# A change to a kernel

A Trainium2 kernel in Tile for eight cores. Each change is traced through the code before it is run; then its result is given, and at the end why.

## The inputs

From the reference program:

~~~python
D_MODEL = 1024
BATCH = 1
SEQ = 2048
DEPTH = 1
GLA_HEADS = 4
GLA_DK = 64
GLA_DV = 128
GLA_QK_WIDTH = GLA_HEADS * GLA_DK
GLA_WIDTH = GLA_HEADS * GLA_DV
GATE_RANK = 16
GATE_NORMALIZER = 16.0
CHUNK = 64
CONV_WIDTH = D_MODEL // 2
CONV_GROUPS = 8
CONV_K = 3
MIX_WIDTH = GLA_WIDTH + CONV_WIDTH
D_FF = int(math.ceil(8 * D_MODEL / 3 / 256) * 256)
NORM_EPS = 1e-6
COL_Q = GLA_QK_WIDTH
COL_K = GLA_QK_WIDTH
COL_V = GLA_WIDTH
COL_G = GLA_WIDTH
COL_A = GATE_RANK
COL_CB = CONV_WIDTH
COL_CC = CONV_WIDTH
COL_CH = CONV_WIDTH
IN_COLS = COL_Q + COL_K + COL_V + COL_G + COL_A + COL_CB + COL_CC + COL_CH
kernel_name = "hymba_gla_shortconv_block"
_drawn_inputs = setup_float32
def setup_float32(seed: int = 0) -> dict:
    key = jax.random.key(0)
    ks = jax.random.split(key, 16)
    f32 = jnp.float32
    n = lambda k, shape, scale: (jax.random.normal(k, shape, f32) * scale)
    return {
        "x": n(ks[0], (BATCH, SEQ, D_MODEL), 1.0),
        "norm1_g": 1.0 + n(ks[1], (DEPTH, D_MODEL), 0.02),
        "w_in": n(ks[2], (DEPTH, D_MODEL, IN_COLS), D_MODEL ** -0.5),
        "w_gate_up": n(ks[3], (DEPTH, GATE_RANK, GLA_QK_WIDTH), GATE_RANK ** -0.5),
        "b_gate": n(ks[4], (DEPTH, GLA_QK_WIDTH), 0.01),
        "gla_norm_g": 1.0 + n(ks[5], (DEPTH, GLA_DV), 0.02),
        "conv_w": n(ks[6], (DEPTH, CONV_K, CONV_WIDTH), CONV_K ** -0.5),
        "w_out": n(ks[7], (DEPTH, MIX_WIDTH, D_MODEL), MIX_WIDTH ** -0.5),
        "norm2_g": 1.0 + n(ks[8], (DEPTH, D_MODEL), 0.02),
        "w_ffn_gate": n(ks[9], (DEPTH, D_MODEL, D_FF), D_MODEL ** -0.5),
        "w_ffn_up": n(ks[10], (DEPTH, D_MODEL, D_FF), D_MODEL ** -0.5),
        "w_ffn_down": n(ks[11], (DEPTH, D_FF, D_MODEL), D_FF ** -0.5),
        "norm_f_g": 1.0 + n(ks[12], (D_MODEL,), 0.02),
    }
def setup_float32(seed=0):
    import zlib
    import numpy as np
    out = dict(_drawn_inputs(seed))
    spreads = {}
    factors = {'b_gate': 8.0, 'gla_norm_g': 6.834, 'norm2_g': 4.98, 'norm_f_g': 2.887}
    for name, (base, spread) in spreads.items():
        noise = np.random.default_rng([zlib.crc32(name.encode()), seed]).standard_normal(out[name].shape)
        drawn = base * np.exp(spread * noise) if base else spread * noise
        out[name] = __import__('jax').numpy.asarray(drawn.astype(out[name].dtype))
    for name, factor in factors.items():
        out[name] = (out[name] * factor).astype(out[name].dtype)
    return out
def setup_inputs():
    return {k: jnp.asarray(v).astype(jnp.bfloat16) for k, v in setup_float32(0).items()}
~~~

## The kernel

This version passes the check below.

~~~python
import numpy as np
import concourse.bass as bass
from concourse import mybir
from concourse.libnrt import PhysicalAddress
from concourse.replica_groups import get_dma_mask_from_physical, logical_to_physical_core_id
BF = mybir.dt.bfloat16
F32 = mybir.dt.float32
ACT = mybir.ActivationFunctionType
ALU = mybir.AluOpType
ENG = mybir.EngineType
D = 1024
FF = 2816
NB = FF // 128
EPS = 1e-6
CQ, CK, CV, CG, CA, CB, CC, CH = 0, 256, 512, 1024, 1536, 1552, 2064, 2576
GROUPS = [list(range(8))]
def input_shard_spec():
    return {}
def kernel(tc, ins, outs):
    with tc.sbuf_pool(name="P", bufs=1) as P, tc.sbuf_pool(name="F", bufs=1) as F, tc.sbuf_pool(
        name="W", bufs=1
    ) as W, tc.psum_pool(name="acc", bufs=4) as PA, tc.psum_pool(name="tp", bufs=2) as PT, tc.psum_pool(
        name="oo", bufs=1
    ) as PO, tc.manual_schedule(engines={ENG.PE, ENG.DVE, ENG.Activation, ENG.Pool, ENG.SP}):
        build(tc, ins, outs, P, F, W, PA, PT, PO)
def build(tc, ins, outs, P, F, W, PA, PT, PO):
    nc = tc.nc
    V, S, G, PE = nc.vector, nc.scalar, nc.gpsimd, nc.tensor
    out = outs[0]
    x = ins["x"]
    w_in, w_out = ins["w_in"][0], ins["w_out"][0]
    w_g, w_u, w_d = ins["w_ffn_gate"][0], ins["w_ffn_up"][0], ins["w_ffn_down"][0]
    SYNC = mybir.DependencyInfo(mybir.DependencyClass.Sync, mybir.DependencyReason.DATA)
    tab = np.zeros((8, 128, 17), np.float32)
    for r in range(8):
        tab[r, :, 0:8] = (np.arange(8) < r).astype(np.float32)
        tab[r, :, 8:16] = np.where(np.arange(8) < r, 0.0, -1e30)
        tab[r, :, 16] = float(r > 0)
    table = nc.inline_tensor(tab, name="rank_table")
    xs = [P.tile([128, D], BF, name=f"x{t}") for t in range(2)]
    xh = F.tile([2, D], BF, name="xh", offset=6144)
    rk = P.tile([128, 17], F32, name="rk")
    off = 0
    def wt(shape, name, dt=BF, at=None):
        nonlocal off
        n = int(np.prod(shape[1:])) * mybir.dt.size(dt)
        o = off if at is None else at
        t = W.tile(shape, dt, name=name, offset=o)
        if at is None:
            off += (n + 63) // 64 * 64
        return t
    held_behind = []
    def load(t, in_, eng=nc.sync):
        d = eng.dma_start(out=t, in_=in_)
        for b in held_behind:
            tc.add_manual_dep(d.ins, b.ins.name, SYNC, reason="exchange_first")
    wi = w_in.rearrange("(o p) c -> p o c", p=128)
    win = {}
    for name, c0, n in [
        ("A", CA, 16), ("K", CK, 256), ("V", CV, 512), ("Q", CQ, 256),
        ("CH", CH, 512), ("CC", CC, 512), ("CB", CB, 512), ("G", CG, 512),
    ]:
        win[name] = (wt([128, 8, n], f"w{name}"), wi[:, :, c0 : c0 + n])
    def load_half(name, hf, eng=nc.sync):
        o = slice(4 * hf, 4 * hf + 4)
        load(win[name][0][:, o, :], win[name][1][:, o, :], eng)
    load_half("K", 0, S)
    pid = nc.sync.partition_id()
    for t in range(2):
        nc.sync.dma_start(out=xs[t][:], in_=x[0, bass.ds(pid * 256 + t * 128, 128), :])
    load_half("K", 1)
    load(win["A"][0][:], win["A"][1])
    hoff = (pid * 256 + 2046) % 2048
    nc.sync.dma_start(out=xh[:], in_=x[0, bass.ds(hoff, 2), :])
    nc.sync.dma_start(out=rk[:], in_=table[bass.ds(pid, 1), :, :].rearrange("o p c -> (o p) c"))
    for hf in range(2):
        load_half("V", hf)
    for name in ("Q", "CH", "CC"):
        load(win[name][0][:], win[name][1])
    wA, wK, wV, wQ, wCH, wCC, wCB, wG = (win[n][0] for n in ("A", "K", "V", "Q", "CH", "CC", "CB", "G"))
    rows1 = P.tile([8, 128], BF, name="rows1")
    rows = P.tile([23, 128], BF, name="rows")
    wup = P.tile([16, 256], BF, name="wup")
    gf = P.tile([128, D], BF, name="gf")
    ident = P.tile([128, 128], BF, name="ident")
    cmf = P.tile([128, 128], F32, name="cmf", tag="oj")
    causal = P.tile([128, 128], mybir.dt.uint16, name="causal")
    warm = P.tile([128, 128], BF, name="warm")
    one = P.tile([128, 1], F32, name="one")
    rst = P.tile([128, 2, 8], F32, name="rst")
    qz = P.tile([128, 2, 2, 256], BF, name="qz")
    pT = [P.tile([128, 4, 128], BF, name=f"pT{c}") for c in range(2)]
    V.memset(warm[:], 0.0)
    V.memset(ident[:], 0.0)
    V.memset(cmf[:], 1.0)
    V.memset(one[:], 1.0)
    mhalf = P.tile([128, 4], F32, name="mhalf")
    V.memset(mhalf[:], -0.5)
    V.memset(rst[:], 1.0)
    V.memset(rst[:, 1, 0:1], 0.0)
    V.memset(qz[:], 0.0)
    for c in range(2):
        V.memset(pT[c][:], 0.0)
    G.dma_start(out=rows1[:], in_=ins["norm1_g"][0].rearrange("(o p) -> o p", p=128))
    G.affine_select(
        out=ident[:], in_=ident[:], pattern=[[-1, 128]], compare_op=ALU.not_equal, fill=1.0, base=0, channel_multiplier=1
    )
    G.dma_start(out=rows[8:10, :], in_=ins["b_gate"][0].rearrange("(o p) -> o p", p=128))
    G.dma_start(out=wup[:], in_=ins["w_gate_up"][0])
    G.dma_start(out=rows[0:8, :], in_=ins["norm2_g"][0].rearrange("(o p) -> o p", p=128))
    G.dma_start(out=rows[10:22, :], in_=ins["conv_w"][0].rearrange("j (o p) -> (j o) p", p=128))
    G.dma_start(out=rows[22:23, :], in_=ins["gla_norm_g"][:, :])
    tiny = P.tile([128, 3], F32, name="tiny")
    S.activation(tiny[:, 0:1], warm[:, 0:1], ACT.Softplus)
    wp = PA.tile([128, 128], F32, name="acc")
    for _ in range(33):
        PE.matmul(wp[:], warm[:], warm[:], start=True, stop=True)
    njunk = [0]
    def junk_():
        njunk[0] += 1
        return P.tile([128, D], BF, name=f"junk{njunk[0]}", tag="junk")
    def rstd(r, ss, extra=EPS, ps0=0):
        n, w = ss.shape[0], ss.shape[-1]
        if extra:
            G.tensor_scalar(r, ss, extra, None, ALU.add)
            ss = r
        G.tensor_tensor(r, ss, mhalf[ps0 : ps0 + n, 0:w], ALU.pow)
    def sq_acc(src, acc, n, ps=128, ds_=slice(0, D)):
        S.activation(junk_()[0:ps, ds_], src, ACT.Square, scale=float(n) ** -0.5, accum_out=acc)
    hps = []
    def evac(dst, c0, pa, pb, g):
        cols = slice(c0, c0 + 128)
        V.tensor_tensor(dst[:, 0:5, cols], pa[:], g[:, 0:5].unsqueeze(2).to_broadcast([128, 5, 128]), ALU.mult)
        for o in range(5, 8):
            S.activation(dst[:, o, cols], pb[:, o - 5, :], ACT.Copy, scale=g[:, o : o + 1])
    def evac8(dst, src, g, c0, n, lo, nd, hi):
        if nd > lo:
            V.tensor_tensor(
                dst[:, lo:nd, c0 : c0 + n],
                src[:, lo:nd, 0:n],
                g[:, lo:nd].unsqueeze(2).to_broadcast([128, nd - lo, n]),
                ALU.mult,
            )
        for o in range(nd, hi):
            S.activation(dst[:, o, c0 : c0 + n], src[:, o, 0:n], ACT.Copy, scale=g[:, o : o + 1])
    hT = P.tile([128, 8, 258], BF, name="hT", tag="hT")
    ssn = P.tile([128, 5], F32, name="ssn")
    msn = P.tile([128, 3], F32, name="msn")
    rsn = P.tile([128, 2], F32, name="rsn")
    rso = P.tile([128, 2], F32, name="rso")
    r2 = P.tile([128, 3], F32, name="r2")
    r2b = P.tile([128, 3, 2], BF, name="r2b")
    g1p = PT.tile([128, 8], BF, name="tp")
    PE.transpose(g1p[:], rows1[:], ident[0:8, 0:8])
    g1 = P.tile([128, 8], F32, name="g1")
    V.tensor_copy(g1[:], g1p[:])
    HF = D // 2
    dj = [P.tile([128, D], BF, name=f"sqs_{t}", tag=f"h{t}") for t in range(2)]
    def ssq(t):
        sq_acc(xs[t][:, 0:HF], ssn[:, 2 * t : 2 * t + 1], D, 128, slice(0, HF))
        V.tensor_tensor_reduce(
            dj[t][:, 0:HF], xs[t][:, HF:D], xs[t][:, HF:D], 1.0 / D, 0.0, ALU.mult, ALU.add, ssn[:, 2 * t + 1 : 2 * t + 2]
        )
        G.tensor_scalar(msn[:, t : t + 1], ssn[:, 2 * t : 2 * t + 1], ssn[:, 2 * t + 1 : 2 * t + 2], EPS, ALU.add, ALU.add)
        rstd(rsn[:, t : t + 1], msn[:, t : t + 1], 0.0)
    for t in range(2):
        hpa = PT.tile([128, 5, 128], BF, name="tp")
        hpb = PA.tile([128, 3, 128], BF, name="acc")
        for o in (5, 6, 7, 4, 0, 1, 2, 3):
            PE.transpose(hpb[:, o - 5, :] if o >= 5 else hpa[:, o, :], xs[t][:, o * 128 : (o + 1) * 128], ident[:])
        hps.append((hpa, hpb))
    for t in range(2):
        ssq(t)
        evac(hT, 2 + t * 128, *hps[t], g1)
    sq_acc(xh[:], ssn[0:2, 4:5], D, 2)
    G.affine_select(
        out=cmf[:], in_=cmf[:], pattern=[[1, 128]], compare_op=ALU.is_ge, fill=0.0, base=0, channel_multiplier=-1
    )
    G.dma_start(out=gf[:], in_=ins["norm_f_g"][:].partition_broadcast(128))
    def mm_T(dst, w, c0, m, lo=2, hi=258):
        for o in range(8):
            PE.matmul(dst, w[:, o, c0 : c0 + m], hT[:, o, lo:hi], start=(o == 0), stop=(o == 7))
    def mm_tok(dst, w, t):
        for o in range(8):
            PE.matmul(dst, hT[:, o, 2 + t * 128 : 130 + t * 128], w[:, o, :], start=(o == 0), stop=(o == 7))
    kp = PA.tile([128, 2, 256], F32, name="acc")
    ap_ = PA.tile([128, 2, 16], F32, name="acc")
    atok = P.tile([128, 2, 16], BF, name="atok")
    def half(dst, w, c0, m, t):
        cols = slice(t * 128, (t + 1) * 128)
        mm_T(dst[:, cols], w, c0, m, 2 + t * 128, 130 + t * 128)
    def a_mm(t):
        mm_tok(ap_[:, t, :], wA, t)
        V.tensor_scalar(atok[:, t, :], ap_[:, t, :], rsn[:, t : t + 1], None, ALU.mult)
    atp = PT.tile([16, 2, 128], BF, name="tp")
    half(kp[:, 0, :], wK, 0, 128, 0)
    half(kp[:, 1, :], wK, 128, 128, 0)
    a_mm(0)
    a_mm(1)
    half(kp[:, 0, :], wK, 0, 128, 1)
    for t in range(2):
        PE.transpose(atp[:, t, :], atok[:, t, :], ident[:])
    aT = P.tile([16, 256], BF, name="aT")
    V.tensor_copy(aT[:].rearrange("p (t n) -> p t n", t=2), atp[:])
    svp = PT.tile([128, 23], BF, name="tp")
    PE.transpose(svp[:], rows[:], ident[0:23, 0:23])
    sv = P.tile([128, 23], F32, name="sv")
    V.tensor_copy(sv[:], svp[:])
    g2, gg = sv[:, 0:8], sv[:, 22:23]
    nbg = P.tile([128, 2], F32, name="nbg")
    V.tensor_scalar(nbg[:], sv[:, 8:10], -1.0, None, ALU.mult)
    half(kp[:, 1, :], wK, 128, 128, 1)
    zp = PA.tile([128, 2, 256], F32, name="acc")
    for p in range(2):
        PE.matmul(zp[:, p, :], wup[:, p * 128 : (p + 1) * 128], aT[:], start=True, stop=True)
    v = P.tile([128, 2, 512], BF, name="v")
    vps = []
    def value_mm(t, lo, hi):
        if lo == 0:
            vps.append(PA.tile([128, 512], F32, name="acc"))
        for o in range(lo, hi):
            PE.matmul(
                vps[t][:], hT[:, o, 2 + t * 128 : 130 + t * 128], wV[:, o, :], start=(o == 0), stop=(o == 7)
            )
    value_mm(0, 0, 8)
    hph = PT.tile([128, 8, 2], BF, name="tp")
    for o in range(8):
        PE.transpose(hph[:, o, :], xh[:, o * 128 : (o + 1) * 128], ident[0:2, 0:2])
    V.reciprocal(r2[:, 0:2], msn[:, 0:2])
    V.tensor_copy(r2b[:, 0:2, 0], r2[:, 0:2])
    V.tensor_tensor(r2b[:, 0:2, 1], r2[:, 0:2], r2b[:, 0:2, 0], ALU.subtract)
    G.tensor_scalar(msn[0:2, 2:3], ssn[0:2, 4:5], EPS, None, ALU.add)
    G.tensor_scalar(rso[:], rsn[:], 128.0**-0.5, None, ALU.mult)
    V.reciprocal(r2[0:2, 2:3], msn[0:2, 2:3])
    V.tensor_tensor(r2[0:2, 2:3], r2[0:2, 2:3], rk[0:2, 16:17], ALU.mult)
    V.tensor_copy(r2b[0:2, 2, 0:1], r2[0:2, 2:3])
    V.tensor_tensor(r2b[0:2, 2, 1:2], r2[0:2, 2:3], r2b[0:2, 2, 0:1], ALU.subtract)
    rp = PA.tile([128, 258], F32, name="acc")
    for c0, n, t in ((0, 2, 2), (2, 128, 0), (130, 128, 1)):
        for i in range(2):
            PE.matmul(
                rp[:, c0 : c0 + n],
                r2b[0:n, t, i : i + 1].to_broadcast([n, 128]),
                ident[0:n, 0:n],
                start=(i == 0),
                stop=(i == 1),
            )
    value_mm(1, 0, 4)
    L = F.tile([128, 2, 256], F32, name="L", offset=0)
    B = F.tile([128, 2, 256], F32, name="B", offset=2048)
    Bc = F.tile([128, 2, 256], F32, name="Bc", offset=4096)
    E1 = F.tile([128, 2, 256], F32, name="E1", offset=6144)
    E2 = F.tile([128, 2, 256], F32, name="E2", offset=8192)
    for p in range(2):
        S.activation(L[:, p, :], zp[:, p, :], ACT.Softplus, bias=nbg[:, p : p + 1], scale=-1.0)
    S.activation(tiny[:, 1:2], L[:, 1, 0:1], ACT.Exp, scale=-1.0)
    snd = P.tile([128, 260], BF, name="snd")
    for p in range(2):
        V.tensor_tensor_scan(
            B[:, p, :], one[:].to_broadcast([128, 256]), L[:, p, :], 0.0, ALU.mult, ALU.add
        )
        for c in range(2):
            s = slice(c * 128, (c + 1) * 128)
            V.tensor_scalar(Bc[:, p, s], B[:, p, s], B[:, p, c * 128 + 63 : c * 128 + 64], None, ALU.subtract)
    S.activation(E2[:], Bc[:], ACT.Exp, scale=1.0 / 16)
    S.activation(v[:, 0, :], vps[0][:], ACT.Copy, scale=r2[:, 0:1])
    kT = P.tile([128, 2, 256], BF, name="kT")
    V.tensor_tensor(kT[:], kp[:], E2[:], ALU.mult)
    R2 = P.tile([128, 258], F32, name="R2")
    V.tensor_copy(R2[:], rp[:])
    evac8(hT, hph, g1, 0, 2, 0, 8, 8)
    V.tensor_copy(causal[:], cmf[:])
    df = P.tile([128, 4, 2], F32, name="df")
    ex = P.tile([128, 4, 2], F32, name="ex")
    et = P.tile([128, 2, 2], F32, name="et")
    V.tensor_copy(df[:, 0, :], Bc[:, :, 127])
    V.tensor_copy(df[:, 1, :], Bc[:, :, 255])
    V.tensor_copy(df[:, 2, :], B[:, :, 63])
    V.tensor_tensor(df[:, 3, :], B[:, :, 191], B[:, :, 127], ALU.subtract)
    V.tensor_copy(snd[:, 256:258], B[:, :, 255])
    V.tensor_tensor(snd[:, 258:260], B[:, :, 255], snd[:, 256:258], ALU.subtract)
    S.activation(ex[:], df[:], ACT.Exp, scale=-1.0 / 16)
    V.tensor_tensor(et[:, 0, :], ex[:, 0, :], ex[:, 2, :], ALU.mult)
    V.tensor_tensor(et[:, 1, :], ex[:, 1, :], ex[:, 3, :], ALU.mult)
    ktp = PT.tile([128, 2, 2, 128], BF, name="tp")
    ktok = P.tile([128, 2, 2, 128], BF, name="ktok")
    for c in range(2):
        for p in range(2):
            PE.transpose(ktp[:, c, p, :], kT[:, p, c * 128 : (c + 1) * 128], ident[:])
    S.copy(ktok[:], ktp[:])
    value_mm(1, 4, 8)
    S.activation(v[:, 1, :], vps[1][:], ACT.Copy, scale=r2[:, 1:2])
    qp = PA.tile([128, 2, 256], F32, name="acc")
    chs, us = [], []
    def conv_h(ct):
        hp_ = PA.tile([128, 258], F32, name="acc")
        mm_T(hp_[:], wCH, ct * 128, 128, 0, 258)
        t = P.tile([128, 258], BF, name=f"chs{ct}")
        S.copy(t[:], hp_[:])
        G.tensor_tensor(t[:], t[:], R2[:], ALU.mult)
        chs.append(t)
    KV = P.tile([128, 2, 2, 128], F32, name="KV")
    for c in range(2):
        if c == 1:
            mm_T(qp[:, 0, :], wQ, 0, 128)
        tp_ = PA.tile([128, 2, 256], F32, name="acc")
        for p in range(2):
            PE.matmul(tp_[:, p, :], ktok[:, c, p, :], v[:, c, p * 256 : (p + 1) * 256], start=True, stop=True)
        for p in range(2):
            for hh in range(2):
                s = slice(hh * 64, hh * 64 + 64)
                src = tp_[s, p, hh * 128 : hh * 128 + 128]
                if c == 0:
                    S.activation(KV[s, c, p, :], src, ACT.Copy, scale=ex[s, c, p : p + 1])
                else:
                    V.tensor_scalar(KV[s, c, p, :], src, ex[s, c, p : p + 1], None, ALU.mult)
    S.activation(E1[:], Bc[:], ACT.Exp, scale=-1.0 / 16)
    mm_T(qp[:, 1, :], wQ, 128, 128)
    conv_h(0)
    for p in range(2):
        V.scalar_tensor_tensor(
            snd[:, p * 128 : (p + 1) * 128], KV[:, 0, p, :], et[:, 1, p : p + 1], KV[:, 1, p, :], ALU.mult, ALU.add
        )
    rcv = P.tile([128, 8, 260], BF, name="rcv")
    with tc.collective(replica_groups=GROUPS, shared_outs=[rcv[:]], sems=1) as cc:
        (rs,) = cc.sems
        inc = cc.remote_dma_broadcast_einops(rcv[:], snd[:], remote_sem=rs, repeat="R p f -> S p R f")
        cc.wait_inc(rs, inc, acquire=[rcv[:]])
        held_behind.append(cc.last_trigger)
    load(wCB[:], win["CB"][1])
    load(wG[:], win["G"][1])
    wO = wt([128, 8, D], "wO")
    wo_v = w_out.rearrange("(o p) c -> p o c", p=128)
    for hf in range(2):
        load(wO[:, 4 * hf : 4 * hf + 4, :], wo_v[:, 4 * hf : 4 * hf + 4, :])
    FC = [(0, 512), (512, 512), (1024, 512), (1536, 512), (2048, 512), (2560, 256)]
    wg_v = w_g.rearrange("(o p) c -> p o c", p=128)
    wu_v = w_u.rearrange("(o p) c -> p o c", p=128)
    g_start = off
    wGs, wUs = [], []
    def load_gu(i, at=None):
        c0, n = FC[i]
        a = wt([128, 8, n], f"wg{i}", at=at)
        load(a[:], wg_v[:, :, c0 : c0 + n])
        b = wt([128, 8, n], f"wu{i}", at=None if at is None else at + n * 16)
        load(b[:], wu_v[:, :, c0 : c0 + n])
        wGs.append(a)
        wUs.append(b)
    for i in range(4):
        load_gu(i)
    held_behind.clear()
    mT = P.tile([128, 8, 256], BF, name="mT")
    ys = {}
    def conv_c(ct):
        cp_ = PA.tile([128, 258], F32, name="acc")
        mm_T(cp_[:], wCC, ct * 128, 128, 0, 258)
        u = P.tile([128, 258], BF, name=f"u{ct}")
        V.tensor_tensor(u[:], cp_[:], chs[ct][:], ALU.mult)
        us.append(u)
    def cw(j, ct):
        return sv[:, 10 + j * 4 + ct : 11 + j * 4 + ct]
    def tap0(ct):
        ys[ct] = P.tile([128, 256], F32, name=f"yy{ct}", tag=f"yy{ct % 3}")
        S.activation(ys[ct][:], us[ct][:, 0:256], ACT.Copy, scale=cw(0, ct))
    yb = {}
    def tap1(ct):
        V.scalar_tensor_tensor(ys[ct][:], us[ct][:, 1:257], cw(1, ct), ys[ct][:], ALU.mult, ALU.add)
    def tap2(ct):
        yb[ct] = P.tile([128, 256], BF, name=f"y{ct}")
        V.scalar_tensor_tensor(yb[ct][:], us[ct][:, 2:258], cw(2, ct), ys[ct][:], ALU.mult, ALU.add)
    def conv_b(ct):
        bp_ = PA.tile([128, 256], F32, name="acc")
        mm_T(bp_[:], wCB, ct * 128, 128)
        V.tensor_tensor(mT[:, 4 + ct, :], bp_[:], yb[ct][:], ALU.mult)
    for p in range(2):
        for hh in range(2):
            s = slice(hh * 64, hh * 64 + 64)
            V.scalar_tensor_tensor(qz[s, p, hh, :], qp[s, p, :], 0.125, E1[s, p, :], ALU.mult, ALU.mult)
    for ct in range(1, 4):
        conv_h(ct)
    tb = P.tile([128, 2, 8], F32, name="tb")
    cs = P.tile([128, 2, 8], F32, name="cs")
    wj = P.tile([128, 2, 8], F32, name="wj")
    ST = P.tile([128, 2, 128], F32, name="ST")
    Sc = P.tile([128, 2, 2, 128], BF, name="Sc")
    S1 = P.tile([128, 2, 128], F32, name="S1")
    wS = F.tile([128, 7, 128], F32, name="wS", offset=0)
    def prefix():
        V.tensor_tensor(
            tb[:],
            rcv[:, :, 256:258].rearrange("p j c -> p c j"),
            rcv[:, :, 258:260].rearrange("p j c -> p c j"),
            ALU.add,
        )
        V.tensor_tensor(tb[:], tb[:], rk[:, 0:8].unsqueeze(1).to_broadcast([128, 2, 8]), ALU.mult)
        V.tensor_tensor_scan(
            cs[:].rearrange("p a b -> p (a b)"),
            rst[:].rearrange("p a b -> p (a b)"),
            tb[:].rearrange("p a b -> p (a b)"),
            0.0,
            ALU.mult,
            ALU.add,
        )
        for p in range(2):
            V.scalar_tensor_tensor(tb[:, p, :], cs[:, p, :], cs[:, p, 7:8], rk[:, 8:16], ALU.subtract, ALU.add)
        S.activation(wj[:], tb[:], ACT.Exp, scale=1.0 / 16)
        S.activation(tiny[:, 2:3], wj[:, 0, 0:1], ACT.Silu)
        G.tensor_tensor(wS[:], rcv[:, 0:7, 128:256], wj[:, 1, 0:7].unsqueeze(2).to_broadcast([128, 7, 128]), ALU.mult)
        G.tensor_tensor(wS[:, 0:3, :], wS[:, 0:3, :], wS[:, 3:6, :], ALU.add)
        G.tensor_tensor(wS[:, 0, :], wS[:, 0, :], wS[:, 1, :], ALU.add)
        G.tensor_tensor(wS[:, 2, :], wS[:, 2, :], wS[:, 6, :], ALU.add)
        G.tensor_tensor(ST[:, 1, :], wS[:, 0, :], wS[:, 2, :], ALU.add)
    def cpred(c, sp):
        V.copy_predicated(
            pT[c][:], causal[:].unsqueeze(1).to_broadcast([128, 4, 128]), sp[:].rearrange("p a b c -> p (a b) c")
        )
    sps = []
    op = [PO.tile([128, 512], F32, name=f"o{c}") for c in range(2)]
    for c in range(2):
        s = slice(c * 128, (c + 1) * 128)
        sp = PA.tile([128, 2, 2, 128], F32, name="acc")
        for p in range(2):
            PE.matmul(sp[:, p, :, :], kT[:, p, s], qz[:, p, :, s], start=True, stop=True)
        sps.append(sp)
    prefix()
    for c in range(2):
        cpred(c, sps[c])
    conv_c(0)
    tap0(0)
    for c in range(2):
        for hd in range(4):
            PE.matmul(
                op[c][:, hd * 128 : (hd + 1) * 128],
                pT[c][:, hd, :],
                v[:, c, hd * 128 : (hd + 1) * 128],
                start=(hd == 0),
                stop=False,
                skip_group_check=True,
            )
    def st0(j):
        if j == 0:
            V.tensor_scalar(ST[:, 0, :], rcv[:, 0, 0:128], wj[:, 0, 0:1], None, ALU.mult)
        else:
            V.scalar_tensor_tensor(
                ST[:, 0, :], rcv[:, j, 0:128], wj[:, 0, j : j + 1], ST[:, 0, :], ALU.mult, ALU.add
            )
    def sc(p, i):
        if i == 0:
            V.scalar_tensor_tensor(S1[:, p, :], ST[:, p, :], et[:, 0, p : p + 1], KV[:, 0, p, :], ALU.mult, ALU.add)
        elif i == 1:
            V.tensor_scalar(Sc[:, 0, p, :], ST[:, p, :], ex[:, 2, p : p + 1], None, ALU.mult)
        else:
            V.tensor_scalar(Sc[:, 1, p, :], S1[:, p, :], ex[:, 3, p : p + 1], None, ALU.mult)
    for j in range(4):
        st0(j)
    conv_c(1)
    tap0(1)
    st0(4)
    tap1(0)
    st0(5)
    tap2(0)
    st0(6)
    conv_c(2)
    tap0(2)
    for p in range(2):
        sc(p, 0)
    tap1(1)
    for p in range(2):
        sc(p, 1)
    tap2(1)
    for p in range(2):
        sc(p, 2)
    conv_c(3)
    tap0(3)
    ss4 = P.tile([128, 2, 4], F32, name="ss4")
    r4 = P.tile([128, 2, 4], F32, name="r4")
    def inter(t):
        s = slice(t * 128, (t + 1) * 128)
        for hd in range(4):
            PE.matmul(
                op[t][:, hd * 128 : (hd + 1) * 128],
                qz[:, hd // 2, hd % 2, s],
                Sc[:, t, hd // 2, :],
                start=False,
                stop=(hd == 3),
                skip_group_check=True,
            )
        oj = P.tile([128, 128], F32, name=f"oj{t}", tag="oj")
        for hd in range(4):
            S.activation(
                oj[:],
                op[t][:, hd * 128 : (hd + 1) * 128],
                ACT.Square,
                scale=rso[:, t : t + 1],
                accum_out=ss4[:, t, hd : hd + 1],
            )
        rstd(r4[:, t, :], ss4[:, t, :])
    sg = P.tile([128, 2, 512], BF, name="sg")
    def gate(t):
        gp = PA.tile([128, 512], F32, name="acc")
        mm_tok(gp[:], wG, t)
        S.activation(sg[:, t, :], gp[:], ACT.Silu, scale=rsn[:, t : t + 1])
    def onorm(t):
        on = P.tile([128, 512], BF, name=f"on{t}")
        for hd in range(4):
            hs = slice(hd * 128, (hd + 1) * 128)
            V.scalar_tensor_tensor(on[:, hs], op[t][:, hs], r4[:, t, hd : hd + 1], sg[:, t, hs], ALU.mult, ALU.mult)
        return on
    def o_to_T(t, on):
        otp = PT.tile([128, 4, 128], BF, name="tp")
        for hd in range(4):
            PE.transpose(otp[:, hd, :], on[:, hd * 128 : (hd + 1) * 128], ident[:])
        V.tensor_scalar(mT[:, 0:4, t * 128 : (t + 1) * 128], otp[:], gg, None, ALU.mult)
    conv_b(0)
    tap1(2)
    tap2(2)
    conv_b(1)
    inter(0)
    tap1(3)
    tap2(3)
    inter(1)
    gate(0)
    conv_b(2)
    on0 = onorm(0)
    gate(1)
    o_to_T(0, on0)
    on1 = onorm(1)
    conv_b(3)
    x1 = [P.tile([128, D], F32, name=f"x1_{t}") for t in range(2)]
    h2T = P.tile([128, 8, 256], BF, name="h2T", tag="hT")
    ss2 = P.tile([128, 2, 4], F32, name="ss2")
    rs2 = P.tile([128, 2], F32, name="rs2")
    h2 = {}
    def proj(t, n, mid=None):
        s = slice(t * 128, (t + 1) * 128)
        mp = PA.tile([128, 512], F32, name="acc")
        for o in range(8):
            PE.matmul(mp[:], mT[:, o, s], wO[:, o, n * 512 : (n + 1) * 512], start=(o == 0), stop=(o == 7))
            if o == 2 and mid:
                mid()
        for q, (lo, hi) in enumerate([(0, 512)] if n == 0 else [(0, 256), (256, 512)]):
            ds_ = slice(n * 512 + lo, n * 512 + hi)
            V.scalar_tensor_tensor(
                x1[t][:, ds_], mp[:, lo:hi], rsn[:, t : t + 1], xs[t][:, ds_], ALU.mult, ALU.add
            )
            sq_acc(x1[t][:, ds_], ss2[:, t, n + q : n + q + 1], D, 128, ds_)
        if n == 0:
            V.tensor_scalar(ss2[:, t, 3:4], ss2[:, t, 0:1], EPS, None, ALU.add)
    def norm2_a(t):
        V.tensor_tensor(ss2[:, t, 3:4], ss2[:, t, 3:4], ss2[:, t, 1:2], ALU.add)
        G.tensor_tensor(ss2[:, t, 3:4], ss2[:, t, 3:4], ss2[:, t, 2:3], ALU.add)
        rstd(rs2[:, t : t + 1], ss2[:, t, 3:4], 0.0)
        hh = P.tile([128, D], BF, name=f"h2_{t}", tag=f"h{t}")
        V.tensor_scalar(hh[:, 0:640], x1[t][:, 0:640], rs2[:, t : t + 1], None, ALU.mult)
        S.activation(hh[:, 640:1024], x1[t][:, 640:1024], ACT.Copy, scale=rs2[:, t : t + 1])
        h2[t] = hh
    def norm2_b(t):
        pa = PT.tile([128, 5, 128], BF, name="tp")
        pb = PT.tile([128, 3, 128], BF, name="tp")
        for o in range(8):
            PE.transpose(pa[:, o, :] if o < 5 else pb[:, o - 5, :], h2[t][:, o * 128 : (o + 1) * 128], ident[:])
        evac(h2T, t * 128, pa, pb, g2)
    fT = F.tile([128, NB, 256], BF, name="fT", offset=0)
    nu = [0]
    def unit(f, t0, n):
        ci, c0 = f // 4, (f % 4) * 128
        gu = PA.tile([128, 2, n], F32, name="acc")
        for k, w in enumerate((wGs[ci], wUs[ci])):
            for o in range(8):
                PE.matmul(
                    gu[:, k, :], w[:, o, c0 : c0 + 128], h2T[:, o, t0 : t0 + n], start=(o == 0), stop=(o == 7)
                )
        sgt = P.tile([128, n], BF, name=f"sgt{nu[0]}", tag=f"sgt{nu[0] % 3}")
        nu[0] += 1
        S.activation(sgt[:], gu[:, 0, :], ACT.Silu)
        V.tensor_tensor(fT[:, f, t0 : t0 + n], gu[:, 1, :], sgt[:], ALU.mult)
    proj(0, 0)
    o_to_T(1, on1)
    proj(0, 1)
    norm2_a(0)
    proj(1, 0)
    proj(1, 1, mid=lambda: norm2_b(0))
    NS = 6
    unit(0, 0, 128)
    norm2_a(1)
    unit(1, 0, 128)
    unit(2, 0, 128)
    unit(3, 0, 128)
    norm2_b(1)
    unit(4, 0, 128)
    unit(5, 0, 128)
    load_gu(4, 0)
    load_gu(5, 16384)
    wd_v = w_d.rearrange("(o p) c -> p o c", p=128)
    wDs = []
    def load_d(a, b, at):
        t = wt([128, b - a, D], f"wD{a}", at=at)
        load(t[:], wd_v[:, a:b, :])
        wDs.extend((t, i) for i in range(b - a))
    load_d(0, 6, 24576)
    load_d(6, 12, 36864)
    for f in range(NS):
        unit(f, 128, 128)
    for f in range(NS, NB):
        unit(f, 0, 256)
    load_d(12, 20, g_start)
    load_d(20, 22, g_start + 16384)
    ev = [wt([128, 8, D], f"every{t}", at=g_start + 32768 + t * 16384) for t in range(2)]
    ov = out[0].rearrange("(r t p) d -> t p r d", r=8, t=2)
    with tc.collective(
        replica_groups=GROUPS, shared_outs=[ev[0][:], ev[1][:]], sems=6, alternate_barrier_sems=True
    ) as cc:
        def deliver(k, t, ps, fo):
            for arm in tc.SwitchCoreId([ENG.Pool, ENG.SP]):
                r = arm.logical % 8
                me = arm.pa.phys
                if r:
                    dst = logical_to_physical_core_id(arm.logical - r, arm.node_id_4)
                    to = PhysicalAddress.from_phys(dst, node_id=arm.node_id_4)
                    cc.remote_dma(
                        ev[t][ps, r, :],
                        fo[ps, :],
                        remote_sem=cc.sems[2 * k + r // 4],
                        pid=to.pnc,
                        routing_id=to.rid,
                        dma_engine_mask=get_dma_mask_from_physical(me, dst),
                    )
                else:
                    cc.wait_entry_barrier(synchronizes=[ev[t][ps]])
                    nc.sync.dma_start(out=ov[t][ps, 0, :], in_=fo[ps, :])
                    for g, rs in enumerate((range(1, 4), range(4, 8))):
                        total = 0
                        for q in rs:
                            peer = logical_to_physical_core_id(arm.logical + q, arm.node_id_4)
                            total += get_dma_mask_from_physical(peer, me).bit_count()
                        sl = slice(rs[0], rs[-1] + 1)
                        cc.wait_inc(cc.sems[2 * k + g], total, acquire=[ev[t][ps, sl, :]])
                        nc.sync.dma_start(out=ov[t][ps, sl, :], in_=ev[t][ps, sl, :])
        yT = P.tile([128, 8, 128], BF, name="yT")
        xg = wt([128, 896], "xg", F32, at=0)
        fo1 = P.tile([128, D], BF, name="fo_1", tag="h1")
        parts = [(0, 2), (2, 4), (4, 6), (6, 7), (7, 8)]
        LAST = len(parts) - 1
        st = {}
        def down_mm(b, i):
            if i == 0:
                st[b] = dict(
                    ss=P.tile([128, 6], F32, name=f"ssl{b}"),
                    rf=P.tile([128, 1], F32, name=f"rfl{b}"),
                )
            lo, hi = parts[i]
            acc = PA.tile([128, hi - lo, 64], F32, name="acc")
            for o in range(lo, hi):
                for f in range(NB):
                    PE.matmul(
                        acc[:, o - lo, :],
                        wDs[f][0][:, wDs[f][1], o * 128 : (o + 1) * 128],
                        fT[:, f, 128 + 64 * b : 192 + 64 * b],
                        start=(f == 0),
                        stop=(f == NB - 1),
                    )
            if i == LAST:
                V.tensor_copy(yT[:, lo:hi, 64 * b : 64 * b + 64], acc[:])
            else:
                S.copy(yT[:, lo:hi, 64 * b : 64 * b + 64], acc[:])
        def down_tok(b, i):
            lo, hi = parts[i]
            ps = slice(64 * b, 64 * b + 64)
            tpb, ss = PT.tile([128, hi - lo, 128], BF, name="tp"), st[b]["ss"]
            top = 64 * b + 64
            for o in range(lo, hi):
                PE.transpose(tpb[0:top, o - lo, :], yT[:, o, 0:top], ident[:])
            ds_ = slice(lo * 128, hi * 128)
            xv = x1[1][ps, ds_]
            x3 = xv.rearrange("p (o d) -> p o d", d=128)
            V.tensor_tensor(x3, tpb[ps], x3, ALU.add)
            S.activation(junk_()[ps, ds_], xv, ACT.Square, scale=1.0 / 32, accum_out=ss[ps, i : i + 1])
            if i < LAST:
                G.tensor_tensor(xg[ps, ds_], xv, gf[ps, ds_], ALU.mult)
            if i == 0:
                G.tensor_scalar(ss[ps, 5:6], ss[ps, 0:1], EPS, None, ALU.add)
            else:
                G.tensor_tensor(ss[ps, 5:6], ss[ps, 5:6], ss[ps, i : i + 1], ALU.add)
            if i == LAST:
                rf = st[b]["rf"]
                rstd(rf[ps, :], ss[ps, 5:6], 0.0, 64 * b)
                V.tensor_scalar(fo1[ps, 0:512], xg[ps, 0:512], rf[ps, :], None, ALU.mult)
                S.activation(fo1[ps, 512:896], xg[ps, 512:896], ACT.Copy, scale=rf[ps, :])
                V.scalar_tensor_tensor(
                    fo1[ps, 896:1024], x1[1][ps, 896:1024], rf[ps, :], gf[ps, 896:1024], ALU.mult, ALU.mult
                )
        ssf = P.tile([128, 3], F32, name="ssf")
        fo = P.tile([128, D], BF, name="fo_0", tag="h0")
        for n in range(2):
            ns = slice(n * 512, (n + 1) * 512)
            dp = PA.tile([128, 512], F32, name="acc")
            for f in range(NB):
                PE.matmul(
                    dp[:], fT[:, f, 0:128], wDs[f][0][:, wDs[f][1], ns], start=(f == 0), stop=(f == NB - 1)
                )
            V.tensor_tensor(x1[0][:, ns], dp[:], x1[0][:, ns], ALU.add)
            sq_acc(x1[0][:, ns], ssf[:, n : n + 1], D, 128, ns)
        V.tensor_scalar(ssf[:, 2:3], ssf[:, 0:1], ssf[:, 1:2], EPS, ALU.add, ALU.add)
        rstd(ssf[:, 0:1], ssf[:, 2:3], 0.0)
        for n in range(2):
            ns = slice(n * 512, (n + 1) * 512)
            V.scalar_tensor_tensor(fo[:, ns], x1[0][:, ns], ssf[:, 0:1], gf[:, ns], ALU.mult, ALU.mult)
        down_mm(0, 0)
        deliver(0, 0, slice(0, 128), fo)
        steps = [(b, i) for b in range(2) for i in range(LAST + 1)]
        for prev, cur in zip(steps, steps[1:]):
            down_mm(*cur)
            down_tok(*prev)
            if prev == (0, LAST):
                deliver(1, 1, slice(0, 64), fo1)
        down_tok(1, LAST)
        deliver(2, 1, slice(64, 128), fo1)
~~~

## The check

Each version is built for the chip and then run in the instruction-level simulator with its race detector on. The run must end, and the outputs must be finite and agree with the reference within bounds. A version can fail by a data race, a semaphore race, a deadlock, NaN or inf, wrong values, a read of memory that it has not written, or a refusal by the build. The simulator fills memory that was never written with NaN and refuses most reads of bytes that still belong to an earlier tile. Tile gives a tile its slot at its first write; tiles of one tag take their slots in the order in which the code first writes them, while other ready work may be reordered; a deadlock over slots is found when the kernel is built.

## Change 1, to the kernel above

~~~diff
--- before.py
+++ after.py
@@ -113,7 +113,7 @@
     tiny = P.tile([128, 3], F32, name="tiny")
     S.activation(tiny[:, 0:1], warm[:, 0:1], ACT.Softplus)
     wp = PA.tile([128, 128], F32, name="acc")
-    for _ in range(33):
+    for _ in range(30):
         PE.matmul(wp[:], warm[:], warm[:], start=True, stop=True)
     njunk = [0]
     def junk_():
@@ -262,14 +262,11 @@
         for c in range(2):
             s = slice(c * 128, (c + 1) * 128)
             V.tensor_scalar(Bc[:, p, s], B[:, p, s], B[:, p, c * 128 + 63 : c * 128 + 64], None, ALU.subtract)
-    S.activation(E2[:], Bc[:], ACT.Exp, scale=1.0 / 16)
+    kT = P.tile([128, 2, 256], BF, name="kT")
+    for p in range(2):
+        S.activation(E2[:, p, :], Bc[:, p, :], ACT.Exp, scale=1.0 / 16)
     S.activation(v[:, 0, :], vps[0][:], ACT.Copy, scale=r2[:, 0:1])
-    kT = P.tile([128, 2, 256], BF, name="kT")
-    V.tensor_tensor(kT[:], kp[:], E2[:], ALU.mult)
-    R2 = P.tile([128, 258], F32, name="R2")
-    V.tensor_copy(R2[:], rp[:])
-    evac8(hT, hph, g1, 0, 2, 0, 8, 8)
-    V.tensor_copy(causal[:], cmf[:])
+    V.tensor_tensor(kT[:, 0, :], kp[:, 0, :], E2[:, 0, :], ALU.mult)
     df = P.tile([128, 4, 2], F32, name="df")
     ex = P.tile([128, 4, 2], F32, name="ex")
     et = P.tile([128, 2, 2], F32, name="et")
@@ -279,15 +276,21 @@
     V.tensor_tensor(df[:, 3, :], B[:, :, 191], B[:, :, 127], ALU.subtract)
     V.tensor_copy(snd[:, 256:258], B[:, :, 255])
     V.tensor_tensor(snd[:, 258:260], B[:, :, 255], snd[:, 256:258], ALU.subtract)
+    V.tensor_tensor(kT[:, 1, :], kp[:, 1, :], E2[:, 1, :], ALU.mult)
+    ktok = P.tile([128, 2, 2, 128], BF, name="ktok")
+    ktp = [PT.tile([128, 2, 128], BF, name="tp") for c in range(2)]
+    for p in range(2):
+        for c in range(2):
+            PE.transpose(ktp[c][:, p, :], kT[:, p, c * 128 : (c + 1) * 128], ident[:])
+    S.copy(ktok[:, 0, :, :], ktp[0][:])
+    V.tensor_copy(ktok[:, 1, :, :], ktp[1][:])
     S.activation(ex[:], df[:], ACT.Exp, scale=-1.0 / 16)
     V.tensor_tensor(et[:, 0, :], ex[:, 0, :], ex[:, 2, :], ALU.mult)
     V.tensor_tensor(et[:, 1, :], ex[:, 1, :], ex[:, 3, :], ALU.mult)
-    ktp = PT.tile([128, 2, 2, 128], BF, name="tp")
-    ktok = P.tile([128, 2, 2, 128], BF, name="ktok")
-    for c in range(2):
-        for p in range(2):
-            PE.transpose(ktp[:, c, p, :], kT[:, p, c * 128 : (c + 1) * 128], ident[:])
-    S.copy(ktok[:], ktp[:])
+    R2 = P.tile([128, 258], F32, name="R2")
+    V.tensor_copy(R2[:], rp[:])
+    evac8(hT, hph, g1, 0, 2, 0, 8, 8)
+    V.tensor_copy(causal[:], cmf[:])
     value_mm(1, 4, 8)
     S.activation(v[:, 1, :], vps[1][:], ACT.Copy, scale=r2[:, 1:2])
     qp = PA.tile([128, 2, 256], F32, name="acc")
@@ -297,8 +300,9 @@
         mm_T(hp_[:], wCH, ct * 128, 128, 0, 258)
         t = P.tile([128, 258], BF, name=f"chs{ct}")
         S.copy(t[:], hp_[:])
-        G.tensor_tensor(t[:], t[:], R2[:], ALU.mult)
         chs.append(t)
+    def conv_r(ct):
+        G.tensor_tensor(chs[ct][:], chs[ct][:], R2[:], ALU.mult)
     KV = P.tile([128, 2, 2, 128], F32, name="KV")
     for c in range(2):
         if c == 1:
@@ -376,8 +380,10 @@
         for hh in range(2):
             s = slice(hh * 64, hh * 64 + 64)
             V.scalar_tensor_tensor(qz[s, p, hh, :], qp[s, p, :], 0.125, E1[s, p, :], ALU.mult, ALU.mult)
+    conv_r(0)
     for ct in range(1, 4):
         conv_h(ct)
+        conv_r(ct)
     tb = P.tile([128, 2, 8], F32, name="tb")
     cs = P.tile([128, 2, 8], F32, name="cs")
     wj = P.tile([128, 2, 8], F32, name="wj")
@@ -427,16 +433,6 @@
         cpred(c, sps[c])
     conv_c(0)
     tap0(0)
-    for c in range(2):
-        for hd in range(4):
-            PE.matmul(
-                op[c][:, hd * 128 : (hd + 1) * 128],
-                pT[c][:, hd, :],
-                v[:, c, hd * 128 : (hd + 1) * 128],
-                start=(hd == 0),
-                stop=False,
-                skip_group_check=True,
-            )
     def st0(j):
         if j == 0:
             V.tensor_scalar(ST[:, 0, :], rcv[:, 0, 0:128], wj[:, 0, 0:1], None, ALU.mult)
@@ -460,18 +456,28 @@
     st0(5)
     tap2(0)
     st0(6)
+    for c in range(2):
+        for hd in range(4):
+            PE.matmul(
+                op[c][:, hd * 128 : (hd + 1) * 128],
+                pT[c][:, hd, :],
+                v[:, c, hd * 128 : (hd + 1) * 128],
+                start=(hd == 0),
+                stop=False,
+                skip_group_check=True,
+            )
     conv_c(2)
     tap0(2)
     for p in range(2):
         sc(p, 0)
+    for p in range(2):
+        sc(p, 1)
     tap1(1)
-    for p in range(2):
-        sc(p, 1)
-    tap2(1)
     for p in range(2):
         sc(p, 2)
     conv_c(3)
     tap0(3)
+    tap2(1)
     ss4 = P.tile([128, 2, 4], F32, name="ss4")
     r4 = P.tile([128, 2, 4], F32, name="r4")
     def inter(t):
~~~

### Trace

1. Hunks in order.
 - Warm-up: `range(33)` becomes `range(30)` on `wp` (tag `acc`).
 - `E2` is made by two Exps, one per `p`; `kT` is declared earlier and its product split into `p=0` and `p=1`, with the `df` and `snd` copies between them. The `R2` copy, `evac8(hT, hph, ...)` and the `causal` copy leave this place.
 - `ktp` becomes a list of two tiles `[128, 2, 128]` BF, tag `tp`, pool `PT` (bufs=2). The transposes loop `p` outer, `c` inner. `ktok` is evacuated half by ScalarE, half by VectorE. The `R2` copy, `evac8` and `causal` copy now follow that evacuation and `et`.
 - `conv_h` loses its Pool multiply, which becomes `conv_r`.
 - `conv_r(0)` comes after the `qz` products; `conv_r(1..3)` follow each `conv_h`.
 - The eight `op` matmuls move from before the `st0` definition to after `st0(6)`.
 - `sc(p, 1)` goes ahead of `tap1(1)`; `tap2(1)` goes after `tap0(3)`.

2. Warm-up. Each of the matmuls has `start=True, stop=True` on `wp`, which nothing reads for a result. Three fewer only shift time. Closed.

3. `E2` and `kT`. `E2[:, p, :]` is written from `Bc[:, p, :]`, which the scan loop fills for both `c`. `kT[:, 0, :]` reads `kp[:, 0, :]` and `E2[:, 0, :]`; `kT[:, 1, :]` likewise for 1. One PSUM input each, output in SBUF: legal for VectorE. All 512 columns of `kT` are written before the transposes. Closed by `V.tensor_tensor(kT[:, 1, :], ...)`, which stands ahead of them.

4. `ktok` bytes. `S.copy(ktok[:, 0, :, :], ktp[0][:])` and `V.tensor_copy(ktok[:, 1, :, :], ktp[1][:])` cover `c=0` and `c=1`. The state matmuls read `ktok[:, c, p, :]`, the same layout as before. The indices agree.

5. Slots of tag `tp`. Pool `PT` has two. Banks: `acc` 4, `tp` 2, `o0` and `o1` one each, 8 in all, so there is no spare. The first writes in code order are `g1p`, `hpa` (t=0), `hpa` (t=1), `atp`, `svp`, `hph`, `ktp[0]`, `ktp[1]`, then `otp`.
 - `g1p` is read by `V.tensor_copy(g1...)`, the `hpa` tiles by `evac`; all gone before `svp` is needed.
 - `atp` is freed by the `aT` copy, `svp` by the `sv` copy. Both are on VectorE, early.
 - `hph` takes one slot when `PE.transpose(hph[:, o, :], ...)` runs. Its only reader is `evac8(hT, hph, g1, 0, 2, 0, 8, 8)`.
 - With `lo=0, nd=8, hi=8`, `evac8` runs its VectorE product over 8 and its ScalarE loop `range(8, 8)` is empty. The release of `hph` therefore hangs on one VectorE instruction.

6. Can both `ktp` tiles get a slot? `ktp[0]` can take the slot that `svp` left. `ktp[1]` needs the slot of `hph`. In the old order, `evac8` stood ahead of the single `ktp` tile, and that one tile needed only one slot anyway.

 In the new order, VectorE has, as written: `kT[:, 1, :]`, then `V.tensor_copy(ktok[:, 1, :, :], ktp[1][:])`, then the two `et` products, then the `R2` copy, then `evac8`. The read that frees `hph` stands behind the read of `ktp[1]` on the same engine.

7. TensorE, by hand. After `value_mm(1, 0, 4)`:
 - trip 1, p=0, c=0: `PE.transpose(ktp[0][:, 0, :], ...)` gets the free slot and runs.
 - trip 2, p=0, c=1: the first write of `ktp[1]`. Slots: one `ktp[0]`, one `hph`. It must wait until `hph` is released.
 - trips 3 and 4 (p=1) are behind trip 2 on TensorE, so `ktp[0][:, 1, :]` is not written either.

 So `S.copy(ktok[:, 0, ...])` waits on trip 3, and `V.tensor_copy(ktok[:, 1, ...])` on trips 2 and 4. Trip 2 waits on `evac8`; `evac8` waits behind that VectorE copy. The cycle is closed: `ktp[1]` → slot of `hph` → `evac8` → VectorE order → copy of `ktp[1]`. Could `ktp[0]` be released instead? No: its reader, the `S.copy`, also needs trip 3.

8. Might `evac8` be moved ahead? It depends on `hph`, `g1` and `hT` columns 0:2, not on `ktok`, so by data it is ready early, and Tile's own scheduler could issue it sooner. The kernel, however, opens `tc.manual_schedule(engines={ENG.PE, ENG.DVE, ENG.Activation, ENG.Pool, ENG.SP})`, which by its name and argument keeps the written order on all five engines, VectorE included. The Trainium skill states that VectorE's queue is strict FIFO, so once issued in that order the chip cannot pass the waiting copy either. What `manual_schedule` does exactly is not printed; that is the only doubt left here.

9. `acc` slots, briefly. `rp` is now held until the `R2` copy. In order come `kp`, `ap_`, `zp`, `vps[0]`, `rp`, `vps[1]`, `qp`, `tp_`. `rp` takes the slot of `ap_`, `vps[1]` that of `zp`, freed by Softplus on ScalarE. `qp` and the first `tp_` take those of `kp` and `vps[0]`, freed by `kT` and the `v` copy. The second `tp_` follows `R2` and the second `v` copy, neither of which waits on it. No cycle here.

10. `conv_r`. `chs[0]` is written by `S.copy`, scaled on Pool in SBUF only, then read by `conv_c(0)` later in the code. For ct=1..3 `conv_r(ct)` follows `conv_h(ct)` directly. `hT[:, :, 0:2]` is written by `evac8` before `conv_h(0)` in code. Values would stand.

11. `op` matmuls. They still precede `inter`, which accumulates with `start=False`; `start=(hd == 0)` still opens each bank, and `pT[c]` is filled by `cpred` earlier. Closed by that order.

12. Taps. `tap0(3)` takes tag `yy0`, last read by `tap2(0)`, which is earlier in the code. `tap2(1)` uses `yy1` and writes `yb[1]` before `conv_b(1)`. `sc(p, 1)` reads `ST` and `ex`, untouched by the taps. Nothing is lost.

13. Weighing. The data flow of every hunk holds; the only fault is over slots. Two `tp` slots must hold `hph`, `ktp[0]` and `ktp[1]` at once, while the instruction that frees `hph` stands behind a reader of `ktp[1]` on VectorE. With the written order kept it is certain on every run and would be met while the kernel is built. The forecast is a deadlock; the remaining chance rests on VectorE work being reordered.

Verdict before the run: it deadlocks (chance of passing: 8 in 100).

### Result

The version deadlocked.

~~~text
concourse.bass_interp.DeadlockException: Deadlock detected!
Tile tp_400 (needed by I-402, InstMatmult from kernel.py::284) is waiting for a slot of tag 'tp' (without tag= or offset=, a tile's tag is its name) of pool 'tp' (bufs=2); all of that tag's slots are held by tp_338, tp_399.
If the tiles on a line above must be live at the same time, raise bufs= for their tag or give some of them another tag.
Core 0, ins I-403, InstMatmult from kernel.py::284 deadlocked waiting for instruction I-402, InstMatmult from kernel.py::284 to start in instruction I-403
Core 0, ins I-404, InstMatmult from kernel.py::284 deadlocked waiting for instruction I-403, InstMatmult from kernel.py::284 to start in instruction I-404
Core 0, ins I-405, InstTensorCopy from kernel.py::285 deadlocked waiting for instruction I-403, InstMatmult from kernel.py::284 to complete in instruction I-405
Core 0, ins I-406, InstTensorCopy from kernel.py::286 deadlocked waiting for instruction I-402, InstMatmult from kernel.py::284 to complete in instruction I-406
Core 0, ins I-406, InstTensorCopy from kernel.py::286 deadlocked waiting for instruction I-404, InstMatmult from kernel.py::284 to complete in instruction I-406
Core 0, ins I-407, InstActivation from kernel.py::287 deadlocked waiting for instruction I-405, InstTensorCopy from kernel.py::285 to start in instruction I-407
Core 0, ins I-408, InstTensorTensor from kernel.py::288 deadlocked waiting for instruction I-407, InstActivation from kernel.py::287 to complete in instruction I-408
Core 0, ins I-408, InstTensorTensor from kernel.py::288 deadlocked waiting for instruction I-406, InstTensorCopy from kernel.py::286 to start in instruction I-408
Core 0, ins I-409, InstTensorTensor from kernel.py::289 deadlocked waiting for instruction I-407, InstActivation
~~~

## Trying a fix

Steps 6 and 7 found it. Line 284 is the transpose: `tp_400` is `ktp[1]`, `tp_399` is `ktp[0]`, `tp_338` is `hph`. I-402 is trip 2, I-403 and I-404 are trips 3 and 4, and I-406 is the VectorE copy ahead of `evac8`.

~~~diff
--- before.py
+++ after.py
@@ -278,4 +278,5 @@
     V.tensor_tensor(snd[:, 258:260], B[:, :, 255], snd[:, 256:258], ALU.subtract)
     V.tensor_tensor(kT[:, 1, :], kp[:, 1, :], E2[:, 1, :], ALU.mult)
+    evac8(hT, hph, g1, 0, 2, 0, 8, 8)
     ktok = P.tile([128, 2, 2, 128], BF, name="ktok")
     ktp = [PT.tile([128, 2, 128], BF, name="tp") for c in range(2)]
@@ -290,5 +291,4 @@
     R2 = P.tile([128, 258], F32, name="R2")
     V.tensor_copy(R2[:], rp[:])
-    evac8(hT, hph, g1, 0, 2, 0, 8, 8)
     V.tensor_copy(causal[:], cmf[:])
     value_mm(1, 4, 8)
~~~

`evac8` needs only `hph` and `g1`, both made earlier, so it frees the slot before VectorE meets the `ktp[1]` copy, and the two `tp` slots then hold `ktp[0]` and `ktp[1]`. No space is added, and `hT` columns 0:2 are still written before `conv_h(0)`. In `acc`, `rp` is released by the `R2` copy, which waits on no later matmul. The remaining risk is a fault hidden behind the moved `op` matmuls or taps; their recounted order shows none. Chance of passing: 92 in 100.

The patched version passed the check.

The pass confirms that reading `hph` ahead of the `ktp[1]` copy ends the ring; no chip ran it. The patch cures the fault and gives up only `evac8`'s delay past the `ktok` copies, `et` and the `R2` copy. By the same reasoning `evac8` could also stand directly ahead of the `ktp[1]` copy, but that place was not run. The forecast's "waits on no later matmul" is false: the `R2` copy stands behind I-406, which waits for transposes written after `rp`'s matmuls. No hunk was tested alone.

## Why change 1 failed

A tile gets its slot at its first write, and a tag with `bufs=2` holds two tiles until their last uses, here reads, have run; the message states the count. Where the written order is kept, as here under `tc.manual_schedule`, the read that frees a slot must therefore not stand, on its engine, behind an instruction that waits, directly or through others, for the tile needing that slot. Before the change, `evac8` stood ahead of a single `ktp` tile, so no reader of `ktp` was in front of it.

On a chip. The build stops while the instructions are being ordered, so no program exists and nothing reaches a chip.

The trace in hindsight. The forecast was right. Step 7 decided it: it ran the transposes trip by trip and found the ring. Step 9 has a false order: "In order come `kp`, `ap_`, `zp`, `vps[0]`, `rp`, `vps[1]`, `qp`, `tp_`". `qp` is first written by `mm_T(qp[:, 0, :], wQ, 0, 128)` under `if c == 1`, after the first `tp_` is written at c=0. So `tp_` comes before `qp`; its conclusion of no `acc` ring stands, as the patched version ran. Step 8 rested on what `manual_schedule` does, which is not printed; the result settles that doubt, since I-408 waits for I-406 to start.

To carry over. When a change splits one tile into two under one tag, or moves a first write or a last read of a tile of that tag, count the tiles held at each first write against `bufs`. Where all slots are held and the written order is kept, check that the read freeing the needed slot does not stand, on its engine, behind an instruction that waits, directly or through others, for that write.
